# A change to a kernel

A Trainium2 kernel in raw Bass. Each change is traced through the code before it is run; then its result is given, and at the end why.

## The inputs

From the reference program:

~~~python
D_MODEL = 1024
BATCH = 1
SEQ = 512
DEPTH = 1
CHUNK = 64
N_META = 16
Q_BLOCK = 128
HEAD_DIM = 64
H_SB = 8
H_DIFF = 4
D_SB = H_SB * HEAD_DIM
D_DIFF = H_DIFF * 2 * HEAD_DIM
D_MIX = D_SB + D_DIFF
D_IN = 3 * D_SB + 3 * D_DIFF
N_BUCKETS = 32
MAX_DISTANCE = 128
N_EXPERTS = 32
TOP_K = 4
D_FF = D_MODEL
SWIGLU_ALPHA = 1.702
SWIGLU_LIMIT = 7.0
EXPERT_BLOCK = 128
NORM_EPS = 1e-6
SUBLN_EPS = 1e-5
NEG_BIG = -1e30
kernel_name = "hymba_stickbreak_diffattn_gptoss_moe"
_drawn_inputs = setup_inputs
def setup_inputs(seed: int = 0) -> dict:
    key = jax.random.key(seed)
    ks = jax.random.split(key, 20)
    f32 = jnp.float32
    nrm = lambda k, shape, s: jax.random.normal(k, shape, f32) * s
    return {
        "x": nrm(ks[0], (BATCH, SEQ, D_MODEL), 1.0),
        "meta_tokens": nrm(ks[1], (N_META, D_MODEL), 1.0),
        "rel_bias": nrm(ks[2], (N_BUCKETS, H_DIFF), 0.3),
        "attn_norm": 1.0 + nrm(ks[3], (DEPTH, D_MODEL), 0.02),
        "w_in": nrm(ks[4], (DEPTH, D_MODEL, D_IN), D_MODEL ** -0.5),
        "w_out": nrm(ks[5], (DEPTH, D_MIX, D_MODEL), D_MIX ** -0.5),
        "lambda_q1": nrm(ks[6], (DEPTH, HEAD_DIM), 0.1),
        "lambda_k1": nrm(ks[7], (DEPTH, HEAD_DIM), 0.1),
        "lambda_q2": nrm(ks[8], (DEPTH, HEAD_DIM), 0.1),
        "lambda_k2": nrm(ks[9], (DEPTH, HEAD_DIM), 0.1),
        "subln_gain": 1.0 + nrm(ks[10], (DEPTH, 2 * HEAD_DIM), 0.02),
        "ffn_norm": 1.0 + nrm(ks[11], (DEPTH, D_MODEL), 0.02),
        "w_router": nrm(ks[12], (DEPTH, D_MODEL, N_EXPERTS), D_MODEL ** -0.5),
        "b_router": nrm(ks[13], (DEPTH, N_EXPERTS), 0.01),
        "w1": nrm(ks[14], (DEPTH, N_EXPERTS, D_MODEL, 2 * D_FF), D_MODEL ** -0.5),
        "b1": nrm(ks[15], (DEPTH, N_EXPERTS, 2 * D_FF), 0.01),
        "w2": nrm(ks[16], (DEPTH, N_EXPERTS, D_FF, D_MODEL), D_FF ** -0.5),
        "b2": nrm(ks[17], (DEPTH, N_EXPERTS, D_MODEL), 0.01),
        "final_norm": 1.0 + nrm(ks[18], (D_MODEL,), 0.02),
    }
def setup_inputs(seed=0):
    import zlib
    import numpy as np
    out = dict(_drawn_inputs(seed))
    spreads = {}
    factors = {'lambda_k2': 4.229, 'b1': 8.0, 'b2': 8.0, 'final_norm': 2.905}
    for name, (base, spread) in spreads.items():
        noise = np.random.default_rng([zlib.crc32(name.encode()), seed]).standard_normal(out[name].shape)
        drawn = base * np.exp(spread * noise) if base else spread * noise
        out[name] = __import__('jax').numpy.asarray(drawn.astype(out[name].dtype))
    for name, factor in factors.items():
        out[name] = (out[name] * factor).astype(out[name].dtype)
    return out
~~~

## The kernel

This version passes the check below. Parts that the changes do not touch are left out, as marked.

~~~python
import numpy as np
import concourse.bass as bass
from concourse import mybir
from contextlib import ExitStack
F32 = mybir.dt.float32
BF16 = mybir.dt.bfloat16
I32 = mybir.dt.int32
U32 = mybir.dt.uint32
ACT = mybir.ActivationFunctionType
ALU = mybir.AluOpType
AX = mybir.AxisListType
P = 128
D = 1024
KT = D // P
T = 512
TT = T // P
META = 16
NKEY = META + T
HD = 64
HS, HF = 8, 4
NE, TOPK = 32, 4
SLOTS = 32
Q = P // SLOTS
QD = D // Q
THR = T // SLOTS
AHEAD = 64
MAXBLK = (T * TOPK + NE * (SLOTS - 1)) // SLOTS
# ... lines 28 to 36 stand in the diff
LAMBDA_INIT = 0.2
HID_LIMIT, HID_ALPHA = 7.0, 1.702
STRIDE = 17
C_ID, C_SLOT, C_EXP, C_D, C_B, C_R, C_CM, C_CA = 0, 128, 160, 161, 162, 163, 164, 165
# ... lines 41 to 44 left out
B_MASK, B_TRI, B_ONE, B_TOK = 0, 128, 256, 384
# ... lines 46 to 86 left out
        self.eng, self.sem, self.n = eng, sem, 0
# ... lines 88 to 91 left out
def build(nc, I, out):
    ctx = ExitStack()
    with ctx:
        def sb(name, shape, dt=F32):
            return ctx.enter_context(nc.sbuf_tensor("sb_" + name, shape, dt))
        def sem(name):
            return ctx.enter_context(nc.semaphore(name))
        btab = nc.dram_tensor("btab", [HF, P, NREL], F32, kind="Internal")
        xfd = nc.dram_tensor("xfd", [Q * T + P, QD], F32, kind="Internal").ap()
        acc = nc.dram_tensor("accd", [T + SLOTS, D], F32, kind="Internal").ap()
        def token_tile(table, t):
            return table[Q * P * t:Q * P * (t + 1), :].rearrange("(p c) n -> p (c n)", c=Q)
        arena = sb("arena", [P, 6 * CH])
        def slot(i):
            return arena[:, i * CH:(i + 1) * CH].rearrange("p (h k n) -> p h k n", h=2, k=KT)
        def w1t(par):
            return arena[:, 3 * par * CH:(3 * par + 2) * CH].rearrange("p (k n) -> p k n", k=KT)
# ... lines 109 to 123 stand in the diff
        ofs += 10 * P
        oflat = dif[:, ofs:ofs + HF * TT * P]
# ... lines 126 to 132 left out
        assert ofs <= CH
        fgain = arena[:, 0:D]
        fh = arena[:, D:5 * D].rearrange("p (t d) -> p t d", t=TT)
        fsq = arena[:, 5 * D:9 * D].rearrange("p (t d) -> p t d", t=TT)
        wo = slot(2)
        o = 3 * CH
        qs = arena[:, o:o + 4 * T].rearrange("p (f q) -> p f q", f=4)
# ... lines 140 to 146 stand in the diff
        o += KT * NKEY
        nT = arena[:, o:o + KT * NKEY].rearrange("p (k n) -> p k n", k=KT)
        mixT = arena[:, o:o + KT * T].rearrange("p (k n) -> p k n", k=KT)
        cstage = arena[:, o:o + NCB]
        o += KT * NKEY
        vreg = arena[:, o:o + 5 * D]
        v = vreg.rearrange("p (t d) -> p t d", t=5)
        o += 5 * D
        bias = arena[:, o:o + HF * NKEY].rearrange("p (h c) -> p h c", h=HF)
        bchunk = arena[0:NE, o:o + D]
        mid = arena[0:NE, o + D:o + D + D // 2].bitcast(BF16)
        o += HF * NKEY
# ... lines 159 to 175 left out
        def turned(o):
            return work[:, o:o + QD].rearrange("p (j n) -> p j n", j=2)
# ... lines 178 to 213 left out
        later1, strib, onesb = cb[:, B_MASK:B_MASK + P], cb[:, B_TRI:B_TRI + P], cb[:, B_ONE:B_ONE + P]
        ca = sb("ca", [P, NCA])
        ident = ca[:, C_ID:C_ID + P]
# ... lines 217 to 240 left out
        PS = ctx.enter_context(nc.psum_tensor("PS", [P, 8, 512], F32))
        PF = PS[:, :, :].rearrange("p b n -> p (b n)")
        ca_in, cb_in, gain_in, meta_in = sem("ca_in"), sem("cb_in"), sem("gain_in"), sem("meta_in")
        x_in = [sem(f"x_in{t}") for t in range(TT)]
        w_in_full = [sem(f"w_in_full{g}") for g in range(6)]
        wo_full, hot_in, lam_in, rout_in = sem("wo_full"), sem("hot_in"), sem("lam_in"), sem("rout_in")
        btab_out, bias_in, bch_in = sem("btab_out"), sem("bias_in"), sem("bch_in")
        pool_step, dve_step, act_step = sem("pool_step"), sem("dve_step"), sem("act_step")
        consts_ready, ss_done, xn_done = sem("consts_ready"), sem("ss_done"), sem("xn_done")
        rinv_ready, eps_ready = sem("rinv_ready"), sem("eps_ready")
        tr_done, nT_ready = sem("tr_done"), sem("nT_ready")
# ... lines 252 to 258 stand in the diff
        lam_exp = sem("lam_exp")
        lo_done = sem("lo_done")
# ... lines 261 to 280 left out
        w1_read, w2_read = sem("w1_read"), sem("w2_read")
        gat_ready, sig_ready, hid_step, act_ready = sem("gat_ready"), sem("sig_ready"), sem("hid_step"), sem("act_ready")
# ... lines 283 to 290 stand in the diff
            return I["w1"][e, c * QD:(c + 1) * QD, :].rearrange("(p j) n -> p j n", j=2)
        def w2v(e, c):
# ... lines 293 to 296 left out
        def _(sp):
            sp.dma_start(mx, I["meta_tokens"]).then_inc(meta_in, 16)
            sp.dma_start(gain, I["attn_norm"].to_broadcast([P, D])).then_inc(gain_in, 16)
# ... lines 300 to 302 left out
            for j, n in enumerate(("lambda_q1", "lambda_k1", "lambda_q2", "lambda_k2")):
                sp.dma_start(lamv[:, j, :], I[n].to_broadcast([P, HD])).then_inc(lam_in, 16)
            for g in range(6):
                sp.dma_start(slot(g // 2)[:, g % 2], I["w_in"][:, g * 512:(g + 1) * 512]
                             .rearrange("(k p) n -> p k n", p=P)).then_inc(w_in_full[g], 16)
            sp.wait_ge(brow_ready, 2)
            sp.dma_start(btab.ap(), brow.unsqueeze(1).to_broadcast([HF, P, NREL])).then_inc(btab_out, 16)
            sp.wait_ge(btab_out, 16)
# ... lines 311 to 320 stand in the diff
            sp.dma_start(br, I["b_router"].to_broadcast([P, NE])).then_inc(rout_in, 16)
            sp.wait_ge(sc_done, 2 * HF * TT)
# ... lines 323 to 325 left out
            sp.dma_start(gain, I["ffn_norm"].to_broadcast([P, D])).then_inc(gain_in, 16)
# ... lines 327 to 332 stand in the diff
                sp.wait_ge(h_ready, 2 * (t + 1))
# ... lines 334 to 338 left out
            sp.dma_start(acc[T:T + SLOTS, :], h[0:SLOTS, 0, :]).then_inc(h_out, 16)
            sp.dma_start(xfd[Q * T:Q * T + P, :], stage[1][:, 0:QD]).then_inc(xf_out[TT - 1], 16)
# ... lines 341 to 367 left out
            sp.dma_start(fgain, I["final_norm"].to_broadcast([P, D])).then_inc(acc_in, 16)
# ... lines 369 to 376 left out
        def _(pool):
# ... lines 378 to 387 stand in the diff
                src = I["b1"][:, c * D:(c + 1) * D] if c < 2 else I["b2"]
                pool.dma_start(bchunk, src).then_inc(bch_in, 16)
                pool.wait_ge(bch_in, 16 * (c + 1))
                cols = slice(c * D, (c + 1) * D)
                step(nc.gpsimd.tensor_copy(low[:, cols], bchunk))
                step(nc.gpsimd.tensor_tensor(bchunk, bchunk, low[:, cols], ALU.subtract))
# ... lines 394 to 398 left out
            pool.wait_ge(ball_ready, 1)
# ... lines 400 to 411 stand in the diff
                pool.wait_ge(list_ready, n + 1)
# ... lines 413 to 450 left out
        def _(act):
            step = Steps(act, act_step)
            def rsqrt(src, y, n, eps):
                rows = slice(0, src.shape[0])
                step(nc.scalar.activation(y, src, ACT.Ln, scale=1.0 / n, bias=eps[rows]))
                act.activation(y, y, ACT.Exp, scale=-0.5).then_inc(rinv_ready, 1)
# ... lines 457 to 462 left out
            def nT_copy(i):
                act.wait_ge(tr_done, i + 1)
                s = 2 * (i % 4)
                rows = META if i == 0 else P
                c0 = 0 if i == 0 else META + (i - 1) * P
                act.activation(nT[:, :, c0:c0 + rows].rearrange("p (b k) n -> p b k n", b=2),
                               PS[:, s:s + 2, :].rearrange("p b (k n) -> p b k n", k=4)[:, :, :, 0:rows],
                               ACT.Copy).then_inc(nT_ready, 1)
            act.wait_ge(eps_ready, 3)
            for i in range(5):
                rows = META if i == 0 else P
# ... lines 474 to 476 left out
                act.activation(PS[0:rows, 2 * (i % 4):2 * (i % 4) + 2, :],
                               srcs[i].rearrange("p (b n) -> p b n", b=2), ACT.Square,
                               accum_out=ss[0:rows, i:i + 1]).then_inc(ss_done, 1)
            act.wait_ge(ss_done, 5)
# ... lines 481 to 539 stand in the diff
                for s in range(2):
                    sc = scb[i % 4][:, s, 0:w]
                    act.activation(sc, sc, ACT.Exp, scale=-1.0, bias=nmd[:, i % 4, s:s + 1],
                                   accum_out=rsd[:, i % 4, s:s + 1]).then_inc(p_ready, 1)
# ... lines 544 to 549 stand in the diff
            def diff_squares(i):
# ... lines 551 to 573 left out
            for t in range(TT):
# ... lines 575 to 579 left out
                act.activation(stT[t % 2].rearrange("p (b k) n -> p b k n", b=2),
                               PS[:, 4:6, :].rearrange("p b (k n) -> p b k n", k=4),
                               ACT.Copy).then_inc(xfT_ready, 1)
# ... lines 583 to 591 left out
            def sigmoid(n, b):
                act.wait_ge(gat_ready, n + 1)
                act.activation(PS[:, 2 + b, 0:QD], gat[b], ACT.Sigmoid, scale=HID_ALPHA).then_inc(sig_ready, 1)
# ... lines 595 to 621 left out
        def _(dve):
# ... lines 623 to 627 left out
            def rsqrt(src, y, n, eps, ready, count):
                rows = slice(0, src.shape[0])
                dve.wait_ge(ready, count)
# ... lines 631 to 634 left out
            def rsqrt_units(src, y, nx, ny, n, eps, ready, count):
                dve.wait_ge(ready, count)
# ... lines 637 to 644 left out
            nc.vector.tensor_copy(identb, ident).then_inc(consts_ready, 1)
# ... lines 646 to 648 left out
            for i in range(5):
                rows = META if i == 0 else P
# ... lines 651 to 654 left out
                nc.vector.scalar_tensor_tensor(stage[i % 2][0:rows, :], srcs[i], rinv[0:rows, i:i + 1],
                                               gain[0:rows, :], ALU.mult, ALU.mult).then_inc(xn_done, 1)
# ... lines 657 to 661 left out
            for j in range(2):
# ... lines 663 to 683 stand in the diff
                        for c in range(3):
                            step(nc.vector.tensor_copy(v[0:META, 4, c0 + c * P:c0 + (c + 1) * P],
                                                       PS[c * 32:c * 32 + META, b, 0:P]))
                        nc.vector.tensor_copy(v[0:META, 4, c0 + 3 * P:c0 + 4 * P],
# ... lines 688 to 709 stand in the diff
                lo = w - P * TT if w > 512 else 0
# ... lines 711 to 715 left out
                bt = bias[:, hh, NKEY - w:NKEY]
                n = 2 * (i % 2)
                if lo:
                    for s in range(2):
                        nc.vector.tensor_tensor_reduce(
                            scb[c][:, s, 0:lo], PS[:, 5, s * META:(s + 1) * META], bt[:, 0:lo], 1.0, FAR,
# ... lines 722 to 729 left out
            def difference(i):
                w = META + P * (i % TT + 1)
# ... lines 732 to 737 left out
                nc.vector.scalar_tensor_tensor(p0, p1, rid[:, c, 2:3], p0, ALU.mult, ALU.add)\
                    .then_inc(a_ready, 1)
            def meta_copy(i):
                dve.wait_ge(aT_done, i + 1)
                nc.vector.tensor_copy(aTb[i % 2][0:META, 4, :], PS[0:META, 6 + i % 2, 0:P])\
                    .then_inc(aTm_ready, 1)
            def keep(i):
# ... lines 745 to 761 stand in the diff
                if i + 1 < HF * TT:
# ... lines 763 to 767 left out
            rsqrt_units(ssd, rinvd, nxd, nyd, 2 * HD, 1e-5, rinv_ready, 2)
            dve.wait_ge(o_kept, HF * TT)
            for hh in range(HF):
                o4 = oall[:, hh * TT:(hh + 1) * TT, :]
                nc.vector.tensor_tensor(
                    o4, o4, rinvd[:, hh * TT:(hh + 1) * TT].unsqueeze(2).to_broadcast([P, TT, P]),
# ... lines 774 to 832 left out
            nc.vector.tensor_scalar(keyd, ident[0:NE, 0:NE], code, None, ALU.mult).then_inc(code_ready, 1)
# ... lines 834 to 842 left out
            nc.vector.tensor_scalar(keyd, ident[0:NE, 0:NE], place, None, ALU.mult).then_inc(place_ready, 1)
# ... lines 844 to 907 left out
            def outputs(n, b):
                dve.wait_ge(y_done, n + 1)
                dve.wait_ge(added, n + 1)
                for c in range(Q):
                    rows = slice(c * SLOTS, (c + 1) * SLOTS)
                    nc.vector.tensor_scalar(yb[b][:, c * QD:(c + 1) * QD], PS[rows, 4, 0:QD],
                                            gates[rows, bass.ds(n, 1)], None, ALU.mult).then_inc(y_ready, 1)
# ... lines 915 to 953 left out
        def _(pe):
            mm = nc.tensor.matmul
            pe.wait_ge(consts_ready, 2)
            for i in range(5):
                rows = META if i == 0 else P
                pe.wait_ge(xn_done, i + 1)
                if i >= 4:
                    pe.wait_ge(nT_ready, i - 3)
                for k in range(KT):
                    last = nc.tensor.transpose(PS[:, 2 * (i % 4) + k // 4, (k % 4) * P:(k % 4) * P + rows],
                                               stage[i % 2][0:rows, k * P:(k + 1) * P], ident[0:rows, 0:rows])
                last.then_inc(tr_done, 1)
            pe.wait_ge(hot_in, 32)
            pe.wait_ge(nT_ready, 5)
            for b in range(2):
# ... lines 969 to 986 stand in the diff
                    elif g in (1, 4):
                        n = NKEY // 2
                        mm(PS[:, b, 0:n], w[:, k, f * P:(f + 1) * P], nT[:, k, 0:n], **io)
                        last = mm(PS[:, b + 1, 0:n], w[:, k, f * P:(f + 1) * P], nT[:, k, n:NKEY], **io)
                    elif f < 4:
                        last = mm(PS[:, b, :], nT[:, k, META + f * P:META + (f + 1) * P], w[:, k, :], **io)
                    else:
# ... lines 994 to 1059 stand in the diff
                    rows = slice(s * HD, (s + 1) * HD)
                    qh = qd[rows, hh, t * P:(t + 1) * P]
                    if lo:
                        if s == 1:
                            pe.wait_ge(lo_done, 2 * hh + 1)
                        mm(PS[:, 5, s * META:(s + 1) * META], qh, kT[rows, 4 + hh, 0:lo],
                           start=True, stop=True).then_inc(lo_done, 1)
                    last = mm(PS[:, b0 + s, 0:w - lo], qh, kT[rows, 4 + hh, lo:w], start=True, stop=True)
                    if s == 0:
                        last.then_inc(sc_done, 1)
                last.then_inc(sc_done, 1)
            def diff_values(i):
# ... lines 1072 to 1078 stand in the diff
                for b in range(t + 1):
                    nc.tensor.transpose(PS[:, 4, b * P:(b + 1) * P],
                                        a[:, META + b * P:META + (b + 1) * P], ident)
                nc.tensor.transpose(PS[0:META, 6 + i % 2, 0:P], a[:, 0:META], ident)\
                    .then_inc(aT_done, 1)
            def diff_product(i):
                hh, t = i // TT, i % TT
                pe.wait_ge(aTx_ready, i + 1)
                pe.wait_ge(aTm_ready, i + 1)
                for j, b in enumerate([*range(t + 1), 4]):
# ... lines 1089 to 1109 stand in the diff
                if i + 3 < HF * TT:
                    diff_scores(i + 3)
                diff_product(i)
            def out_part(u, k0, k1):
                t, n = u // 2, u % 2
                for k in range(k0, k1):
                    last = mm(PS[:, u % 4, :], mixT[:, k, t * P:(t + 1) * P], wo[:, n, k, :],
                              start=k == 0, stop=k == KT - 1)
                return last
            def out_tile(t):
                for u in (2 * t, 2 * t + 1):
                    if u >= 4:
# ... lines 1122 to 1127 stand in the diff
            for hh in range(HF):
                pe.wait_ge(on_ready, hh + 1)
                for t in range(TT):
                    last = nc.tensor.transpose(PS[:, 4 + hh, t * P:(t + 1) * P], oall[:, hh * TT + t, :], ident)
                last.then_inc(oT_done, 1)
            pe.wait_ge(diff_ready, HF)
            def turn_tokens(t):
# ... lines 1135 to 1137 left out
                for k in range(KT):
# ... lines 1139 to 1168 left out
            mm(PS[0:NE, 7, 0:NE], onesf, keyd, start=True, stop=True).then_inc(codes_done, 1)
            pe.wait_ge(place_ready, 1)
            mm(PS[0:NE, 7, 0:NE], onesf, keyd, start=True, stop=True).then_inc(places_done, 1)
            pe.wait_ge(nb_ready, 1)
            mm(PS[0:NE, 7, 0:2], later, nb2, start=True, stop=True).then_inc(bs_done, 1)
# ... lines 1174 to 1178 left out
            mm(PS[0:1, 4, NE:2 * NE], ee[:, 0:1], at, start=True, stop=True).then_inc(tab_done, 1)
# ... lines 1180 to 1289 left out
~~~

## The check

Each version is built for the chip and then run in the instruction-level simulator with its race detector on. The run must end, and the outputs must be finite and agree with the reference within bounds. A version can fail by a data race, a semaphore race, a deadlock, NaN or inf, wrong values, a read of memory that it has not written, or a refusal by the build. The simulator fills memory that was never written with NaN and refuses most reads of bytes that still belong to an earlier tile.

## Change 1, to the kernel above

~~~diff
--- before.py
+++ after.py
@@ -28,9 +28,10 @@
 NG = MAXBLK + 7
 CH = 8192
 WID = [META + P * (t + 1) for t in range(TT)]
-OFF = [sum(WID[t + 1:]) for t in range(TT)]
 ZW = sum(WID)
-WTW = 5 * 512
+HALVES = ((3, 0), (2, 1))
+HW = ZW // 2
+ROUNDS = HS
 REL0 = NKEY - 1
 NREL = 656
 NEG, FAR = -1e30, 3e38
@@ -109,15 +110,14 @@
         def w2t(par):
             return arena[:, (3 * par + 2) * CH:(3 * par + 3) * CH].rearrange("p (k n) -> p k n", k=KT)
         stick = arena[:, 0:CH]
-        ub = [stick[:, i * ZW:(i + 1) * ZW] for i in range(2)]
-        sgb = [stick[:, (2 + i) * ZW:(3 + i) * ZW] for i in range(3)]
-        pref = stick[:, 5 * ZW:6 * ZW + 1]
+        ub, pref = stick[:, 0:ZW], stick[:, ZW:2 * ZW + 1]
+        sgb = [stick[:, 2 * ZW + 4 + i * ZW:2 * ZW + 4 + (i + 1) * ZW] for i in range(2)]
+        o = 4 * ZW + 4
+        wTx, wTd, wTm = (stick[:, o + a * P:o + b * P].rearrange("p (b q) -> p b q", q=P)
+                         for a, b in ((0, 6), (6, 10), (10, 14)))
+        assert o + 14 * P <= CH
         dif = arena[:, CH:2 * CH]
         scb = [dif[:, 2 * i * NKEY:2 * (i + 1) * NKEY].rearrange("p (s n) -> p s n", s=2) for i in range(4)]
-        wTb = [arena[:, 2 * CH + i * WTW:2 * CH + (i + 1) * WTW] for i in range(2)]
-        wTx = [x[:, 0:4 * T].rearrange("p (b q) -> p b q", b=TT) for x in wTb]
-        wTd = [x.rearrange("p (b q) -> p b q", b=TT) for x in wTb]
-        wTm = [x[:, 4 * T:5 * T] for x in wTb]
         ofs = 8 * NKEY
         aTb = [dif[:, ofs + i * 5 * P:ofs + (i + 1) * 5 * P].rearrange("p (b q) -> p b q", b=5)
                for i in range(2)]
@@ -140,7 +140,8 @@
         o += 4 * T
         qd = arena[:, o:o + 4 * T].rearrange("p (f q) -> p f q", f=4)
         o += 4 * T
-        zmask = arena[:, o:o + ZW]
+        zmask = [arena[:, o + i * ZW:o + (i + 1) * ZW] for i in range(2)]
+        assert o + 2 * ZW <= 4 * CH
         o = 4 * CH
         h = arena[:, o:o + TT * D].rearrange("p (t d) -> p t d", t=TT)
         kT = arena[:, o:o + KT * NKEY].rearrange("p (f n) -> p f n", f=KT)
@@ -252,7 +253,7 @@
         brow_mm, brow_ready, ball_ready = sem("brow_mm"), sem("brow_ready"), sem("ball_ready")
         zeros_ready, masked = sem("zeros_ready"), sem("masked")
         proj_done, q_ready, kv_ready = sem("proj_done"), sem("q_ready"), sem("kv_ready")
-        z_done = [sem("z_done0"), sem("z_done1")]
+        z_done, zlo_done, mix_kept = sem("z_done"), sem("zlo_done"), sem("mix_kept")
         u_ready, sg_ready, scan_done, w_ready = sem("u_ready"), sem("sg_ready"), sem("scan_done"), sem("w_ready")
         tp_done, wa_ready, wd_ready = sem("tp_done"), sem("wa_ready"), sem("wd_ready")
         pv_done, stick_ready = sem("pv_done"), sem("stick_ready")
@@ -283,8 +284,22 @@
         actT_done, actT_ready, y_ready, y_out = sem("actT_done"), sem("actT_ready"), sem("y_ready"), sem("y_out")
         acc_in, fin_sq, fin_ready, out_out = sem("acc_in"), sem("fin_sq"), sem("fin_ready"), sem("out_out")
         fin_sq_odd = sem("fin_sq_odd")
-        units = [(g, i) for g in range(6) for i in range(5 if g in (2, 5) else 4)]
+        units = [(g, i) for g in range(3) for i in range(5 if g == 2 else 4)]
+        units += [(g, i) for i in range(4) for g in (3, 4, 5)] + [(5, 4)]
         is_q = [g in (0, 3) for g, _ in units]
+        EARLY = 8
+        banks = [(2 * (u % 4), 2 * (u % 4) + 1) if g == 1 else (2 * (u % 4),)
+                 for u, (g, _) in enumerate(units[:EARLY])]
+        banks += [(3,), (4,), (5,), (3,), (4,)]
+        banks += [(5,), (3, 4), (5,), (3,), (4, 5), (3,)] * 2 + [(4,)]
+        PSTEPS = KT * (len(units) - EARLY)
+        def evicted(u):
+            return sum(is_q[:u + 1]) if is_q[u] else u + 1 - sum(is_q[:u + 1])
+        def before_in_banks(u):
+            return max((x for x in range(u) if set(banks[x]) & set(banks[u])), default=None)
+        def place_of(r, j):
+            return min(28 + (5 * (6 * r + j) + 1) // 2, PSTEPS)
+        FIRST_SCORES = 20
         MT = (1, 2, 3, 4)
         block = ctx.enter_context(nc.Block())
         def w1v(e, c):
@@ -311,10 +326,11 @@
             sp.wait_ge(ball_ready, 1)
             sp.dma_start(bias, bass.AP(btab, REL0 - META - (T - P), [[NREL - 1, P], [P * NREL, HF], [1, NKEY]]))\
                 .then_inc(bias_in, 16)
-            sp.wait_ge(stick_ready, HS // 2)
+            sp.wait_ge(proj_done, len(units))
             for n in range(2):
                 sp.dma_start(wo[:, n], I["w_out"][:, n * 512:(n + 1) * 512]
                              .rearrange("(k p) n -> p k n", p=P)).then_inc(wo_full, 16)
+            sp.wait_ge(stick_ready, ROUNDS)
             for c in range(2):
                 sp.dma_start(w1t(0)[:, 2 * c:2 * c + 2, :], w1v(0, c)).then_inc(w1_full[0][c], 16)
             sp.dma_start(wr, I["w_router"].rearrange("(k p) e -> p k e", p=P)).then_inc(rout_in, 16)
@@ -327,6 +343,7 @@
             sp.wait_ge(oT_done, HF)
             for c in range(2, 4):
                 sp.dma_start(w1t(0)[:, 2 * c:2 * c + 2, :], w1v(0, c)).then_inc(w1_full[0][c], 16)
+            sp.wait_ge(mix_kept, 1)
             for c in range(2):
                 sp.dma_start(w1t(1)[:, 2 * c:2 * c + 2, :], w1v(1, c)).then_inc(w1_full[1][c], 16)
             for t in range(TT):
@@ -378,10 +395,12 @@
             step = Steps(pool, pool_step)
             pool.dma_start(cstage, I["cb"]).then_inc(cb_in, 16)
             zero = Steps(pool, zeros_ready)
-            zero(nc.gpsimd.memset(zmask, 0.0))
+            zero(nc.gpsimd.memset(arena[:, 3 * CH + 8 * T:3 * CH + 8 * T + 2 * ZW], 0.0))
             pool.wait_ge(consts_ready, 2)
-            for t in range(TT):
-                zero(nc.gpsimd.tensor_copy(zmask[:, OFF[t] + WID[t] - P:OFF[t] + WID[t]], later1))
+            for half, tiles in enumerate(HALVES):
+                for s in range(2):
+                    for end in (WID[tiles[0]], HW):
+                        zero(nc.gpsimd.tensor_copy(zmask[half][:, s * HW + end - P:s * HW + end], later1))
             step(nc.gpsimd.memset(ball[:, :], 0.0))
             low = ball[0:NE, :]
             for c in range(3):
@@ -400,12 +419,13 @@
             pool.wait_ge(bias_in, 16)
             nc.gpsimd.memset(bias[0:HD, :, NKEY - HD:NKEY], -NEG).then_inc(masked, 1)
             pool.wait_ge(masked, 1)
-            pool.wait_ge(proj_done, sum(g < 4 for g, _ in units))
+            pool.wait_ge(proj_done, EARLY)
+            zero(nc.gpsimd.memset(wTm, 0.0))
+            pool.wait_ge(proj_done, len(units))
             for i in range(2):
                 zero(nc.gpsimd.memset(aTb[i][:, 4, :], 0.0))
-            pool.wait_ge(proj_done, len(units))
-            for i in range(2):
-                zero(nc.gpsimd.memset(wTm[i], 0.0))
+            pool.wait_ge(stick_ready, ROUNDS)
+            nc.gpsimd.tensor_copy(mixT[:, 0:4, :], qs).then_inc(mix_kept, 1)
             def gather(n, b):
                 if not (isinstance(n, int) and n == 0):
                     pool.wait_ge(gather_turn, n)
@@ -481,59 +501,66 @@
             rsqrt(ss, rinv, D, eps6)
             for i in range(5):
                 nT_copy(i)
-            for u, (g, f) in enumerate(units):
-                if not is_q[u]:
-                    continue
-                act.wait_ge(proj_done, u + 1)
-                b = 2 * (u % 4)
-                if g == 0:
-                    act.activation(qs[:, f, :], PS[:, b, :], ACT.Copy).then_inc(q_ready, 2)
-                    continue
-                act.activation(qd[:, f, :], PS[:, b, :], ACT.Copy, scale=-(HD ** -0.5)).then_inc(q_ready, 2)
+            def query_copies(u0, u1):
+                for u in range(u0, u1):
+                    if not is_q[u]:
+                        continue
+                    g, f = units[u]
+                    act.wait_ge(proj_done, u + 1)
+                    if g == 0:
+                        act.activation(qs[:, f, :], PS[:, banks[u][0], :], ACT.Copy).then_inc(q_ready, 1)
+                    else:
+                        act.activation(qd[:, f, :], PS[:, banks[u][0], :], ACT.Copy, scale=-(HD ** -0.5))\
+                            .then_inc(q_ready, 1)
+            query_copies(0, EARLY)
             act.wait_ge(lam_exp, 1)
             act.activation(lsum, lsum, ACT.Exp).then_inc(lam_exp, 1)
-            def stick_gates(hh):
-                z = PF[:, 3 * (hh % 2) * 512:3 * (hh % 2) * 512 + ZW]
-                act.wait_ge(z_done[hh % 2], hh // 2 + 1)
-                if hh >= 2:
-                    act.wait_ge(scan_done, hh - 1)
-                act.activation(ub[hh % 2], z, ACT.Sigmoid, scale=-(HD ** -0.5)).then_inc(u_ready, 1)
-                if hh >= 3:
-                    act.wait_ge(tp_done, 4 * (hh - 2))
-                act.activation(sgb[hh % 3], z, ACT.Sigmoid, scale=HD ** -0.5).then_inc(sg_ready, 1)
-            def stick_copies(hh):
-                w = wTd[hh % 2]
-                turned = PS[:, 6, :].rearrange("p (b q) -> p b q", b=TT)
-                act.wait_ge(tp_done, 4 * hh + 1)
-                if hh == 0:
-                    act.wait_ge(zeros_ready, 9)
-                act.activation(w[:, 0:3, P:2 * P], turned[:, 0:3, :], ACT.Copy).then_inc(wa_ready, 1)
-                act.activation(w[:, 0, 3 * P:4 * P], turned[:, 3, :], ACT.Copy).then_inc(wa_ready, 1)
-                act.wait_ge(tp_done, 4 * hh + 2)
-                act.activation(wTm[hh % 2][0:META, :], PS[0:META, 7, :], ACT.Copy).then_inc(wa_ready, 1)
-                act.wait_ge(tp_done, 4 * hh + 3)
-                act.activation(w[:, 0:2, 2 * P:3 * P], turned[:, 0:2, :], ACT.Copy).then_inc(wa_ready, 1)
-            def stick_out(f):
-                act.wait_ge(pv_done, f + 1)
-                act.activation(mixT[:, f, :], PS[:, 6, :], ACT.Copy).then_inc(stick_ready, 1)
+            def stick_gates(r, out, scale, ready):
+                out2 = out.rearrange("p (s n) -> p s n", s=2)
+                act.activation(out2[:, :, 0:512], PS[:, 0:2, :], ACT.Sigmoid, scale=scale).then_inc(ready, 1)
+                act.activation(out2[:, :, 512:HW], PS[:, 2, 0:2 * (HW - 512)].rearrange("p (s n) -> p s n", s=2),
+                               ACT.Sigmoid, scale=scale).then_inc(ready, 1)
+            def stick_stay(r):
+                act.wait_ge(z_done, 2 * r + 2)
+                if r >= 1:
+                    act.wait_ge(scan_done, r)
+                stick_gates(r, ub, -(HD ** -0.5), u_ready)
+            def stick_take(r):
+                if r >= 2:
+                    act.wait_ge(tp_done, 4 * (r - 1))
+                stick_gates(r, sgb[r % 2], HD ** -0.5, sg_ready)
+            def turned(n):
+                return PS[:, 6 + n % 2, :].rearrange("p (b q) -> p b q", q=P)
+            done = EARLY
             act.preload_act_table(ACT.Sigmoid)
-            stick_gates(0)
-            stick_gates(1)
-            stick_copies(0)
-            stick_gates(2)
-            stick_copies(1)
-            stick_gates(3)
-            for f in range(2, HS // 2):
-                stick_gates(2 * f)
-                stick_out(f - 2)
-                stick_copies(2 * f - 2)
-                stick_gates(2 * f + 1)
-                stick_copies(2 * f - 1)
-            stick_out(HS // 2 - 2)
-            act.preload_act_table_set("natural_log_exp_and_others")
-            stick_copies(HS - 2)
-            stick_copies(HS - 1)
-            stick_out(HS // 2 - 1)
+            stick_stay(0)
+            stick_take(0)
+            for r in range(ROUNDS):
+                upto = EARLY + place_of(r, 0) // KT
+                query_copies(done, upto)
+                done = upto
+                if r + 1 < ROUNDS:
+                    stick_stay(r + 1)
+                act.wait_ge(tp_done, 4 * r + 1)
+                act.activation(wTx[:, 0:4, :], turned(5 * r), ACT.Copy).then_inc(wa_ready, 1)
+                if r + 1 < ROUNDS:
+                    stick_take(r + 1)
+                else:
+                    act.preload_act_table_set("natural_log_exp_and_others")
+                act.wait_ge(tp_done, 4 * r + 2)
+                act.activation(wTx[:, 4:6, :], turned(5 * r + 1)[:, 0:2, :], ACT.Copy).then_inc(wa_ready, 1)
+                upto = EARLY + place_of(r, 3) // KT
+                query_copies(done, upto)
+                done = upto
+                act.wait_ge(tp_done, 4 * r + 4)
+                if r == 0:
+                    act.wait_ge(zeros_ready, 10)
+                act.activation(wTm[0:META, :, :], turned(5 * r + 3)[0:META, :, :], ACT.Copy).then_inc(wa_ready, 1)
+                act.wait_ge(pv_done, r + 1)
+                low, high = sorted(HALVES[r % 2])
+                act.activation(qs[:, r // 2, :].rearrange("p (t q) -> p t q", q=P)[:, low:high + 1:high - low, :],
+                               turned(5 * r + 4)[:, 0:2, :], ACT.Copy).then_inc(stick_ready, 1)
+            query_copies(done, len(units))
             def diff_exp(i):
                 w = META + P * (i % TT + 1)
                 act.wait_ge(sc_ready, 2 * i + 2)
@@ -544,6 +571,8 @@
             def diff_copies(i):
                 t = i % TT
                 act.wait_ge(aT_done, i + 1)
+                if i == 0:
+                    act.wait_ge(zeros_ready, 12)
                 act.activation(aTb[i % 2][:, 0:t + 1, :],
                                PS[:, 4, 0:(t + 1) * P].rearrange("p (b q) -> p b q", q=P),
                                ACT.Copy).then_inc(aTx_ready, 1)
@@ -663,21 +692,18 @@
                 step(nc.vector.tensor_tensor(lamv[:, 2 * j, :], lamv[:, 2 * j, :], lamv[:, 2 * j + 1, :], ALU.mult))
                 step(nc.vector.reduce_sum(lsum[:, j:j + 1], lamv[:, 2 * j, :], AX.X))
             nc.vector.tensor_scalar(gcol, gcol, 1.0 - LAMBDA_INIT, None, ALU.mult).then_inc(lam_exp, 1)
-            first = True
-            for u, (g, f) in enumerate(units):
-                if is_q[u]:
-                    continue
-                dve.wait_ge(proj_done, u + 1)
-                if first:
-                    dve.wait_ge(nT_ready, 5)
-                    dve.wait_ge(xn_done, 5)
-                    first = False
-                b = 2 * (u % 4)
-                if g in (1, 4):
-                    ft = f + (0 if g == 1 else 4)
-                    nc.vector.tensor_copy(kT[:, ft, :].rearrange("p (b n) -> p b n", b=2),
-                                          PS[:, b:b + 2, 0:NKEY // 2]).then_inc(kv_ready, 1)
-                else:
+            def kept_copies(u0, u1):
+                for u in range(u0, u1):
+                    if is_q[u]:
+                        continue
+                    g, f = units[u]
+                    dve.wait_ge(proj_done, u + 1)
+                    b = banks[u][0]
+                    if g in (1, 4):
+                        ft = f + (0 if g == 1 else 4)
+                        nc.vector.tensor_copy(kT[:, ft, :].rearrange("p (b n) -> p b n", b=2),
+                                              PS[:, b:b + 2, 0:NKEY // 2]).then_inc(kv_ready, 1)
+                        continue
                     c0 = 0 if g == 2 else 512
                     if f == 4:
                         step(nc.vector.memset(v[:, 4, c0:c0 + 512], 0.0))
@@ -688,22 +714,38 @@
                                               PS[96:96 + META, b, 0:P]).then_inc(kv_ready, 1)
                     else:
                         nc.vector.tensor_copy(v[:, f, c0:c0 + 512], PS[:, b, :]).then_inc(kv_ready, 1)
+            dve.wait_ge(nT_ready, 5)
+            dve.wait_ge(xn_done, 5)
+            done = EARLY + FIRST_SCORES // KT
+            kept_copies(0, done)
             dve.wait_ge(lam_exp, 2)
             step(nc.vector.tensor_tensor(nlam, lsum[:, 1:2], lsum[:, 0:1], ALU.subtract))
             step(nc.vector.tensor_scalar(nlam, nlam, -LAMBDA_INIT, None, ALU.add))
-            def stick_weights(hh):
-                dve.wait_ge(u_ready, hh + 1)
-                if hh >= 1:
-                    dve.wait_ge(w_ready, hh)
-                nc.vector.tensor_tensor_scan(pref[:, 0:ZW][:, ::-1], ub[hh % 2][:, ::-1], zmask[:, ::-1], 1.0,
+            def stick_weights(r):
+                dve.wait_ge(u_ready, 2 * r + 2)
+                if r >= 1:
+                    dve.wait_ge(w_ready, r)
+                nc.vector.tensor_tensor_scan(pref[:, 0:ZW][:, ::-1], ub[:, ::-1], zmask[r % 2][:, ::-1], 1.0,
                                              ALU.mult, ALU.max).then_inc(scan_done, 1)
-                dve.wait_ge(scan_done, hh + 1)
-                dve.wait_ge(sg_ready, hh + 1)
-                nc.vector.tensor_tensor(sgb[hh % 3], sgb[hh % 3], pref[:, 1:ZW + 1], ALU.mult).then_inc(w_ready, 1)
-            def stick_own(hh):
-                dve.wait_ge(tp_done, 4 * hh + 4)
-                nc.vector.tensor_tensor(wTd[hh % 2][:, :, 0:P], PS[:, 7, :].rearrange("p (b q) -> p b q", b=TT),
-                                        strib.unsqueeze(1).to_broadcast([P, TT, P]), ALU.mult).then_inc(wd_ready, 1)
+                dve.wait_ge(scan_done, r + 1)
+                dve.wait_ge(sg_ready, 2 * r + 2)
+                nc.vector.tensor_tensor(sgb[r % 2], sgb[r % 2], pref[:, 1:ZW + 1], ALU.mult).then_inc(w_ready, 1)
+            step(nc.vector.memset(pref[:, ZW:ZW + 1], 1.0))
+            dve.wait_ge(zeros_ready, 9)
+            stick_weights(0)
+            for r in range(ROUNDS):
+                upto = EARLY + place_of(r, 0) // KT
+                kept_copies(done, upto)
+                done = upto
+                if r + 1 < ROUNDS:
+                    stick_weights(r + 1)
+                upto = EARLY + place_of(r, 2) // KT
+                kept_copies(done, upto)
+                done = upto
+                dve.wait_ge(tp_done, 4 * r + 3)
+                nc.vector.tensor_tensor(wTd, PS[:, 6 + r % 2, :].rearrange("p (b q) -> p b q", q=P),
+                                        strib.unsqueeze(1).to_broadcast([P, 4, P]), ALU.mult).then_inc(wd_ready, 1)
+            kept_copies(done, len(units))
             def scores(i):
                 hh, t, c = i // TT, i % TT, i % 4
                 w = META + P * (t + 1)
@@ -745,17 +787,8 @@
                 dve.wait_ge(o_done, i + 1)
                 nc.vector.tensor_scalar(oall[:, i, :], PS[:, 6 + i % 2, 0:P], rid[:, i % 4, 0:1], None, ALU.mult)\
                     .then_inc(o_kept, 1)
-            step(nc.vector.memset(pref[:, ZW:ZW + 1], 1.0))
-            dve.wait_ge(zeros_ready, 5)
-            stick_weights(0)
-            for hh in range(HS - 2):
-                stick_weights(hh + 1)
-                stick_own(hh)
-            stick_weights(HS - 1)
             scores(0)
-            stick_own(HS - 2)
             scores(1)
-            stick_own(HS - 1)
             difference(0)
             scores(2)
             for i in range(HF * TT):
@@ -969,18 +1002,21 @@
                 mm(PS[0:HF, b, 0:328], rs[0:NE, 0:HF], hot[:, b * 328:(b + 1) * 328],
                    start=True, stop=True).then_inc(brow_mm, 1)
             pe.wait_ge(brow_ready, 2)
-            for u, (g, f) in enumerate(units):
-                if u >= 4:
-                    nq, nkv = sum(is_q[:u - 3]), u - 3 - sum(is_q[:u - 3])
-                    if is_q[u - 4]:
-                        pe.wait_ge(q_ready, 2 * nq)
-                    else:
-                        pe.wait_ge(kv_ready, nkv)
-                if f == 0:
-                    pe.wait_ge(w_in_full[g], 16)
-                b = 2 * (u % 4)
-                w = slot(g // 2)[:, g % 2]
-                for k in range(KT):
+            def project(k0, k1):
+                for i in range(k0, k1):
+                    u, k = i // KT, i % KT
+                    g, f = units[u]
+                    if k == 0:
+                        x = before_in_banks(u)
+                        if x is not None:
+                            pe.wait_ge(q_ready if is_q[x] else kv_ready, evicted(x))
+                        if u == EARLY:
+                            for x in (EARLY - 2, EARLY - 1):
+                                pe.wait_ge(q_ready if is_q[x] else kv_ready, evicted(x))
+                        if f == 0:
+                            pe.wait_ge(w_in_full[g], 16)
+                    b = banks[u][0]
+                    w = slot(g // 2)[:, g % 2]
                     io = dict(start=k == 0, stop=k == KT - 1)
                     if g in (0, 3):
                         last = mm(PS[:, b, :], w[:, k, f * P:(f + 1) * P], nT[:, k, META:NKEY], **io)
@@ -994,66 +1030,108 @@
                         for c in range(4):
                             last = mm(PS[c * 32:c * 32 + META, b, 0:P], nT[:, k, 0:META],
                                       w[:, k, c * P:(c + 1) * P], **io)
-                last.then_inc(proj_done, 1)
-            pieces = [(t, c, min(c + 512 - c % 512, OFF[t] + WID[t])) for t in reversed(range(TT))
-                      for c in sorted({OFF[t], *(x for x in (512, 1024) if OFF[t] < x < OFF[t] + WID[t])})]
-            def stick_scores(f):
-                if f >= 1:
-                    pe.wait_ge(sg_ready, 2 * f)
-                for t, c0, c1 in pieces:
-                    for s in range(2):
-                        rows = slice(s * HD, (s + 1) * HD)
-                        last = mm(PF[:, 3 * s * 512 + c0:3 * s * 512 + c1], qs[rows, f, t * P:(t + 1) * P],
-                                  kT[rows, f, c0 - OFF[t]:c1 - OFF[t]], start=True, stop=True, skip_group_check=True)
-                        if (t, c1) == (0, ZW):
-                            last.then_inc(z_done[s], 1)
-            def stick_turn(hh):
-                w = sgb[hh % 3]
-                def turn(bank, i, t, b):
-                    c = OFF[t] + META + b * P
-                    return nc.tensor.transpose(PS[:, bank, i * P:(i + 1) * P], w[:, c:c + P], ident)
-                pe.wait_ge(w_ready, hh + 1)
-                if hh >= 1:
-                    pe.wait_ge(wa_ready, 4 * hh)
-                if hh >= 2 and hh % 2 == 0:
-                    pe.wait_ge(stick_ready, hh // 2)
-                for i, (t, b) in enumerate(((1, 0), (2, 1), (3, 2), (3, 0))):
-                    last = turn(6, i, t, b)
+                    if k == KT - 1:
+                        last.then_inc(proj_done, 1)
+            def stick_scores(r):
+                f, tiles = r // 2, HALVES[r % 2]
+                low, split = [], WID[tiles[0]]
+                for t, c0, c1 in ((tiles[0], 0, split), (tiles[1], split, HW)):
+                    low += [(t, c0, x, max(x, c0), min(y, c1)) for x, y in ((0, 512), (512, HW)) if c0 < y and x < c1]
+                def part(s, high, sem=None):
+                    rows = slice(s * HD, (s + 1) * HD)
+                    for t, c0, x, a, b in low:
+                        if (x > 0) == high:
+                            o = (HW - 512) * s + a - 512 if high else a
+                            last = mm(PS[:, 2 if high else s, o:o + b - a], qs[rows, f, t * P:(t + 1) * P],
+                                      kT[rows, f, a - c0:b - c0], start=True, stop=True, skip_group_check=True)
+                    return last
+                if r >= 1:
+                    pe.wait_ge(sg_ready, 2 * r)
+                part(0, True).then_inc(zlo_done, 1)
+                part(1, False)
+                part(0, False).then_inc(z_done, 1)
+                pe.wait_ge(zlo_done, r + 1)
+                part(1, True).then_inc(z_done, 1)
+            def crossed(r):
+                tiles = HALVES[r % 2]
+                return [(t, b) for t in tiles for b in range(t)]
+            def column(r, s, t):
+                tiles = HALVES[r % 2]
+                return s * HW + (0 if t == tiles[0] else WID[tiles[0]])
+            def turn(r, n, i, c, width):
+                return nc.tensor.transpose(PS[0:width, 6 + n % 2, i * P:(i + 1) * P], sgb[r % 2][:, c:c + width], ident)
+            def turn_first(r):
+                pe.wait_ge(w_ready, r + 1)
+                if r >= 1:
+                    pe.wait_ge(wa_ready, 3 * r)
+                for i, (s, (t, b)) in enumerate([(0, x) for x in crossed(r)] + [(1, crossed(r)[0])]):
+                    last = turn(r, 5 * r, i, column(r, s, t) + META + b * P, P)
                 last.then_inc(tp_done, 1)
-                if hh >= 1:
-                    pe.wait_ge(wd_ready, hh)
-                for t in range(TT):
-                    last = nc.tensor.transpose(PS[0:META, 7, t * P:(t + 1) * P], w[:, OFF[t]:OFF[t] + META], ident)
+            def turn_second(r):
+                if r >= 1:
+                    pe.wait_ge(stick_ready, r)
+                for i, (t, b) in enumerate(crossed(r)[1:]):
+                    last = turn(r, 5 * r + 1, i, column(r, 1, t) + META + b * P, P)
                 last.then_inc(tp_done, 1)
-                pe.wait_ge(wa_ready, 4 * hh + 2)
-                for i, (t, b) in enumerate(((2, 0), (3, 1))):
-                    last = turn(6, i, t, b)
+            def turn_own(r):
+                pe.wait_ge(wa_ready, 3 * r + 1)
+                for i in range(4):
+                    t = HALVES[r % 2][i % 2]
+                    last = turn(r, 5 * r + 2, i, column(r, i // 2, t) + META + t * P, P)
                 last.then_inc(tp_done, 1)
-                pe.wait_ge(wa_ready, 4 * hh + 3)
-                for t in range(TT):
-                    last = turn(7, t, t, t)
+            def turn_meta(r):
+                pe.wait_ge(wa_ready, 3 * r + 2)
+                for i in range(4):
+                    last = turn(r, 5 * r + 3, i, column(r, i // 2, HALVES[r % 2][i % 2]), META)
                 last.then_inc(tp_done, 1)
-            def stick_values(f):
-                pe.wait_ge(wa_ready, 8 * f + 8)
-                pe.wait_ge(wd_ready, 2 * f + 2)
-                for a in range(TT):
-                    for s in range(2):
-                        hh = 2 * f + s
-                        mm(PS[s * HD:(s + 1) * HD, 6, a * P:T], v[:, a, hh * HD:(hh + 1) * HD], wTx[s][:, a, a * P:T],
-                           start=a == 0, stop=False, skip_group_check=True)
-                for s in range(2):
-                    hh = 2 * f + s
-                    last = mm(PS[s * HD:(s + 1) * HD, 6, :], v[:, 4, hh * HD:(hh + 1) * HD], wTm[s],
-                              start=False, stop=True, skip_group_check=True)
+            def stick_values(r):
+                pe.wait_ge(wd_ready, r + 1)
+                pe.wait_ge(wa_ready, 3 * r + 3)
+                f, tiles = r // 2, HALVES[r % 2]
+                ring = 6 + (5 * r + 4) % 2
+                for i, t in enumerate(tiles):
+                    col = P * sorted(tiles).index(t)
+                    for b in range(t + 2):
+                        for s in range(2):
+                            hh = 2 * f + s
+                            if b < t:
+                                w = wTx[:, 3 * s + crossed(r).index((t, b)), :]
+                            else:
+                                w = wTd[:, 2 * s + i, :] if b == t else wTm[:, 2 * s + i, :]
+                            last = mm(PS[s * HD:(s + 1) * HD, ring, col:col + P],
+                                      v[:, min(b, 4) if b <= t else 4, hh * HD:(hh + 1) * HD], w,
+                                      start=i == 0 and b == 0, stop=b == t + 1, skip_group_check=True)
                 last.then_inc(pv_done, 1)
+            pos = KT * EARLY + FIRST_SCORES
+            project(0, pos)
+            pe.wait_ge(kv_ready, 4)
+            stick_scores(0)
+            for r in range(ROUNDS):
+                for j in range(6):
+                    to = KT * EARLY + place_of(r, j)
+                    project(pos, to)
+                    pos = to
+                    if j == 0 and r + 1 < ROUNDS:
+                        stick_scores(r + 1)
+                    if j == 1:
+                        turn_first(r)
+                    if j == 2:
+                        turn_second(r)
+                    if j == 3:
+                        turn_own(r)
+                    if j == 4:
+                        turn_meta(r)
+                    if j == 5:
+                        stick_values(r)
+            project(pos, KT * len(units))
             pe.wait_ge(kv_ready, sum(not q for q in is_q))
-            pe.wait_ge(q_ready, 2 * sum(is_q))
+            pe.wait_ge(q_ready, sum(is_q))
             def diff_scores(i):
                 hh, t, b0 = i // TT, i % TT, 2 * (i % 2)
                 w = META + P * (t + 1)
                 lo = w - P * TT if w > 512 else 0
                 if i < 2:
-                    pe.wait_ge(sg_ready, HS)
+                    pe.wait_ge(sg_ready, 2 * ROUNDS)
                 else:
                     pe.wait_ge(sc_ready, 2 * i - 2)
                 for s in range(2):
@@ -1072,7 +1150,7 @@
                 t = i % TT
                 pe.wait_ge(a_ready, i + 1)
                 if i < 2:
-                    pe.wait_ge(stick_ready, HS // 2)
+                    pe.wait_ge(stick_ready, ROUNDS)
                 else:
                     pe.wait_ge(o_kept, i - 1)
                 a = scb[i % 4][:, 0, :]
@@ -1089,21 +1167,8 @@
                     last = mm(PS[:, 6 + i % 2, 0:P], aTb[i % 2][:, b, :],
                               v[:, b, 512 + hh * P:512 + (hh + 1) * P], start=j == 0, stop=b == 4)
                 last.then_inc(o_done, 1)
-            stick_scores(0)
-            stick_scores(1)
-            stick_turn(0)
-            stick_turn(1)
-            for f in range(2, HS // 2):
-                stick_scores(f)
-                stick_values(f - 2)
-                stick_turn(2 * f - 2)
-                stick_turn(2 * f - 1)
-            stick_values(HS // 2 - 2)
             diff_scores(0)
             diff_scores(1)
-            stick_turn(HS - 2)
-            stick_turn(HS - 1)
-            stick_values(HS // 2 - 1)
             diff_scores(2)
             for i in range(HF * TT):
                 diff_values(i)
@@ -1122,6 +1187,7 @@
                         pe.wait_ge(h_ready, u - 3)
                     out_part(u, 4 if u < 4 else 0, KT).then_inc(op_done, 1)
             pe.wait_ge(wo_full, 32)
+            pe.wait_ge(mix_kept, 1)
             pe.wait_ge(sc_ready, 2 * HF * TT)
             for u in range(4):
                 out_part(u, 0, 4)
~~~

### Trace

1. Diff, hunk by hunk.
- Constants: `HALVES = ((3, 0), (2, 1))`, `HW`, `ROUNDS = HS`; `OFF` and `WTW` go.
- `stick` layout: single `ub`, `pref`, two `sgb`, then `wTx`, `wTd`, `wTm`, all in slot 0.
- `zmask` becomes a list of two masks behind `qd`.
- Semaphores: `z_done` is single; `zlo_done`, `mix_kept` are new.
- `units`, `banks`, `evicted`, `before_in_banks`, `place_of`: projections are interleaved with the stick rounds.
- SP: `wo` waits on `proj_done`, w1(0) on `stick_ready`, w1(1) on `mix_kept`.
- Pool: zmask fill, `wTm` zeros, copy of `qs` to `mixT`.
- ACT: `query_copies`, gates, copies, stick output into `qs`.
- DVE: `kept_copies`, `stick_weights`, own-block masking.
- PE: `project`, `stick_scores`, four turns, `stick_values`, then the old difference part.

2. Space. `WID` = 144, 272, 400, 528; ZW = 1344; HW = 672 = 528+144 = 400+272. `ub` is 0..1344, `pref` 1344..2689, `sgb` 2692..5380, the w blocks 5380..7172, under CH = 8192. `zmask` is 28672..31360, under 32768. Slot 0 held the weights of groups 0 and 1, read by units 0..7. ACT's first write of `ub` waits for `z_done` 2, which PE raises after the first 20 steps of the later projections; the Trainium skill (TensorE) says matmuls complete in program order, so those weight reads are over. Pool's `wTm` memset waits for `proj_done` 8. Closed.

3. Projection banks. There are 4+4+5+12+1 = 26 units, and 8+5+12+1 = 26 bank entries. Does `max` hide an owner when a unit has two banks? u14 (3,4): earlier owners 11 and 12, both kv, so the count for 12 covers 11. u17 (4,5): 14 and 15, kv. u20 (3,4): 18 and 17, kv. u23 (4,5): 20 and 21, kv. The single-bank ones are u8→5, u9→6, u10→6, u11→8, u12→9, u13→10, u15→13 (query), u16→14, u18→16, u19→17, u21→19, u22→20, u24→22, u25→23. Every eviction is covered.

4. Scores. Even r: tile 3 gives 0..512 and 512..528, tile 0 gives 528..672. Odd r: tile 2 gives 0..400, tile 1 gives 400..512 and 512..672. High parts share bank 2: head 0 in 0..160, head 1 in 160..320. Heads lie in different row groups, and the Trainium skill (PSUM) says row tiles may not access one bank together; `pe.wait_ge(zlo_done, r + 1)` stands before `part(1, True)`, which closes it. The next round waits for `sg_ready` 2r. `qs` for all four f is ready, since u7 waited for `q_ready` 4; `kT` for f 0..3 is covered by `kv_ready` 4.

5. Gates. `stick_stay(r)` waits `scan_done` r, so the sole `ub` is free. `stick_take(r)` waits `tp_done` 4(r-1), which ends the turns of round r-2, the last user of that `sgb`. Each gate raises its semaphore twice, and DVE waits 2r+2. Closed.

6. Ring of banks 6 and 7, index n = 5r+k. Previous user of a bank is n-2. First: prior meta copy, `wa_ready` 3r. Second: prior values copy, `stick_ready` r. Own: `wa_ready` 3r+1. Meta: `wa_ready` 3r+2. Values: `wd_ready` r+1. Own blocks are in bank 6+r%2, matching DVE's read. Block indices also fit: `wTx` 0..3 from the first turn, 4..5 from the second, `3*s + index` in the values. Accumulation starts once per head; the second tile's columns have clear bits and overwrite. Closed.

7. Zero counts. 1+8 = 9 for DVE, 10 after `wTm`, 12 after `aTb`: these match the waits 9, 10, 12.

8. Does `stick_values(0)` have all of `v`? It reads `v[:, 4, ...]` for the meta keys (b = t+1) and `v[:, 0..3]`. These are written by DVE for units 8..12; unit 12 is (2, 4), which memsets `v[:, 4, 0:512]` and fills rows 0:META.

Places for round 0: j=0 gives 28, j=2 gives 28+11//2 = 33, j=3 gives 36, j=4 gives 38, j=5 gives 41. PE thus runs projection steps 0..40 before `stick_values(0)`; unit 12 is steps 32..39, and step 40 is the first of unit 13.

9. DVE's order. Before the loop: `done = EARLY + 20 // 8` = 10, so units up to 9 are copied. In r=0: `place_of(0, 0) // KT` = 3, upto 11, copies unit 10; `stick_weights(1)`; `place_of(0, 2) // KT` = 33//8 = 4, upto 12, `kept_copies(11, 12)` copies unit 11; then the own-block multiply raises `wd_ready` to 1. In r=1: 43//8 = 5, upto 13, and only now is unit 12 copied into `v[:, 4]`. So the write comes after `wd_ready` 1 on DVE.

10. Does any other PE wait order that write before the read? `stick_values(0)` waits `wd_ready` 1 and `wa_ready` 3. `wa_ready` comes from ACT, whose waits are `z_done`, `scan_done`, `tp_done`, `zeros_ready` and `proj_done`; none sees unit 12's copy (the `scan_done` and `sg`/`w` chain precedes it). PE's kv waits: initially 4; u11 waits evicted(8), u12 evicted(9), u13 waits x = 10, evicted(10) = 11-4 = 7. Unit 12's copy is kv number 9 (units 4..12). The first wait that covers it is u14's, at step 48, after the values of round 0. The suspicion stands: DVE's memset and four copies into `v[:, 4, 0:512]` are unordered with PE's read of `v[:, 4, 0:64]` and `v[:, 4, 64:128]`.

11. Could timing hide it? DVE can begin after `proj_done` 13, near step 39; PE turns the meta columns, waits for one ACT copy, and reads soon after. Either result is possible in data, but the missing edge is present on every schedule. If the read wins, it meets old bytes of that region; whether anyone wrote them stands in lines left out.

12. Remaining places. Round 1's values reach the same tile after u14's wait: `place_of(1, 2)` = 28+41//2 = 48, and step 48 is run by j=3, before j=5. So only round 0 is exposed. `wo` waits all projections; `mixT` is copied after `proj_done` 26 and `stick_ready` 8; w1(1) waits `mix_kept` and `oT_done`. The `qs` output overwrites only tiles whose scores are complete.

13. Weighing. Layout, banks, ring and counts close. The one fault is the read of `v[:, 4]` in `stick_values(0)`, with no wait on `kv_ready` 9. A race detector should report DVE's write against PE's read; wrong or stale data would be a secondary face of the same gap. Forecast: a data race.

Verdict before the run: it fails with a data race (chance of passing: 6 in 100).

### Result

The version failed with a data race.

~~~text
RaceCondition: Single-core race (core 0)
READ(sb_arena) without proper synchronization with prior op WRITE(sb_arena) which is DVE instruction #40, but this READ is only synchronized with DVE instructions through #39.
Prior Instruction I-1066 : DVE Memset wait:S[proj_done]>=13 out=[dt.float32@sb_arena_set+45312:[[49152, 128], [1, 512]]] mode=Const constant=0  update:S[dve_step]++1
Current Instruction I-2570 :  PE Matmult out=[dt.float32@PS_set+3200:[[4096, 64], [1, 128]]] in=[dt.float32@sb_arena_set+6660:[[49152, 128], [1, 128]], dt.float32@sb_arena_set+45312:[[49152, 128], [1, 64]]] start_tensor_calc=False stop_tensor_calc=True tile_size=(128, 64) tile_position=(0, 0) 
~~~

## Trying a fix

Step 10 found it: memset #40, of `v[:, 4]`, misses the matmul's clock, which ends at #39. `stick_values(0)` must wait for unit 12, `kv_ready` 9. Likewise `meta_copy(0)` lacks `zeros_ready` 12, since the change lowered ACT's early wait to 10; both waits are added.

~~~diff
--- before.py
+++ after.py
@@ -782,4 +782,6 @@
             def meta_copy(i):
                 dve.wait_ge(aT_done, i + 1)
+                if i == 0:
+                    dve.wait_ge(zeros_ready, 12)
                 nc.vector.tensor_copy(aTb[i % 2][0:META, 4, :], PS[0:META, 6 + i % 2, 0:P])\
                     .then_inc(aTm_ready, 1)
@@ -1086,4 +1088,6 @@
                 last.then_inc(tp_done, 1)
             def stick_values(r):
+                if r == 0:
+                    pe.wait_ge(kv_ready, evicted(EARLY + 4))
                 pe.wait_ge(wd_ready, r + 1)
                 pe.wait_ge(wa_ready, 3 * r + 3)
~~~

`evicted(12)` is 13 - 4 = 9. PE has issued steps 0..40 by then, so `proj_done` 13 is raised, and DVE reaches unit 12 straight after its own-block multiply of round 0: no cycle. Pool's twelfth zero needs only `proj_done` 26, not `meta_copy`. Later `aTb` uses follow `aTx_ready` 1. The remaining risk is a further unordered access that the first race hid, especially one in lines left out. Chance of passing: 80 in 100.

The patched version passed the check.

The pass confirms the order for `v[:, 4]`; no chip was run. The patch cures the fault, giving up the overlap of round 0's values with unit 12's copy. The `meta_copy` hunk was not run alone, so no run shows that it was needed. "lowered ACT's early wait to 10" is false: it rose from 9, formerly all of Pool's zeros, to 10 of 12. "needs only `proj_done` 26" omits Pool's earlier waits, `bias_in` and `masked` among them.

## Why change 1 failed

What decides is that `kv_ready` covers an operand only from the count its last copy raises. The message shows that no other path orders the pair. In the passing kernel, `pe.wait_ge(kv_ready, sum(not q for q in is_q))` stood before every stick round; the change leaves it after the loop.

A chip would be exposed too: the Trainium skill's architecture page says engines synchronize only through semaphores, so PE could take bytes from before or amid the rewrite.

The trace in hindsight. The forecast was right. Steps 8 to 10 decided it. Step 10's list of ACT's waits is incomplete: it leaves out `lam_exp` and the waits before it. DVE raises `lam_exp` before its first kept copy, so the conclusion stands.

Step 11 places the turn of the meta columns too late, after step 39: j=4 stops at 38, so `turn_meta(0)` follows step 37. Of the projection steps, only step 40 stands between step 39 and the values.

Step 13's "The one fault" is likely false. Step 7 counts 12 correctly but does not ask which engines wait for it. The change has ACT wait for 12, yet DVE's `meta_copy(0)` writes what Pool zeroes after a wait for `aT_done` alone. The patched version adds the wait there, but that second race was never reported by a run.

Step 11's old bytes rest on left-out lines. The result settles only the `v[:, 4]` doubt.

To carry over. When projections are interleaved with their consumers and a wait for all of them moves behind the loop, list every operand, including the short meta-key tile, with the first round that reads it. Before that read, find a wait, direct or through another engine's semaphore, that is ordered after the operand's own last write.
